# A change to a kernel

A Trainium2 kernel in Tile. Each change is traced through the code before it is run; then its result is given, and at the end why.

## The inputs

From the reference program:

~~~python
D_MODEL = 1024
BATCH = 1
SEQ = 256
DEPTH = 4
GRID_W = 64
CTX_LEN = 256
N_MIXERS = 3
D_FF = 4 * D_MODEL
EPS = 1e-6
GLA_HEADS = 4
GLA_KEY_DIM = D_MODEL // 2
GLA_VAL_DIM = D_MODEL
GLA_DK = GLA_KEY_DIM // GLA_HEADS
GLA_DV = GLA_VAL_DIM // GLA_HEADS
GLA_RANK = 16
GLA_TAU = 16.0
GLA_CHUNK = 64
CONV_WIDTH = 31
CONV_PAD = CONV_WIDTH // 2
ATTN_HEAD_DIM = 64
ATTN_Q_HEADS = D_MODEL // ATTN_HEAD_DIM
ATTN_KV_HEADS = 4
ATTN_GROUP = ATTN_Q_HEADS // ATTN_KV_HEADS
ATTN_Q_DIM = ATTN_Q_HEADS * ATTN_HEAD_DIM
ATTN_KV_DIM = ATTN_KV_HEADS * ATTN_HEAD_DIM
ATTN_BLOCK = 128
ATTN_SCALE = ATTN_HEAD_DIM ** -0.5
ROPE_THETA = 10000.0
N_GLA = (DEPTH + 2) // 3
N_CONV = (DEPTH + 1) // 3
N_ATTN = DEPTH // 3
kernel_name = "hybrid_gla_conformer_gqa_dit_trunk"
_drawn_inputs = setup_inputs
def setup_inputs(seed: int = 0) -> dict:
    key = jax.random.key(seed)
    ks = iter(jax.random.split(key, 40))
    D = D_MODEL
    def nrm(shape, scale):
        return jax.random.normal(next(ks), shape, jnp.float32) * scale
    return {
        "x": nrm((BATCH, SEQ, D), 1.0),
        "c": nrm((BATCH, D), 1.0),
        "ctx": nrm((BATCH, CTX_LEN, D), 1.0),
        "c_ctx": nrm((D,), 1.0),
        "w_mod": nrm((DEPTH, D, 6 * D), 0.5 * D ** -0.5),
        "b_mod": nrm((DEPTH, 6 * D), 0.01),
        "g_norm_mix": 1.0 + nrm((DEPTH, D), 0.02),
        "g_norm_mlp": 1.0 + nrm((DEPTH, D), 0.02),
        "w_mlp_in": nrm((DEPTH, D, D_FF), D ** -0.5),
        "w_mlp_out": nrm((DEPTH, D_FF, D), D_FF ** -0.5),
        "gla_w_in": nrm((N_GLA, D, 2 * GLA_KEY_DIM + 2 * GLA_VAL_DIM), D ** -0.5),
        "gla_w_g1": nrm((N_GLA, 2, D, GLA_RANK), D ** -0.5),
        "gla_w_g2": nrm((N_GLA, 2, GLA_RANK, GLA_KEY_DIM), GLA_RANK ** -0.5),
        "gla_b_g": nrm((N_GLA, 2, GLA_KEY_DIM), 0.1),
        "gla_g_head": 1.0 + nrm((N_GLA, GLA_DV), 0.02),
        "gla_w_out": nrm((N_GLA, GLA_VAL_DIM, D), GLA_VAL_DIM ** -0.5),
        "conv_w_pw1": nrm((N_CONV, D, 2 * D), D ** -0.5),
        "conv_b_pw1": nrm((N_CONV, 2 * D), 0.01),
        "conv_w_dw": nrm((N_CONV, CONV_WIDTH, D), CONV_WIDTH ** -0.5),
        "conv_b_dw": nrm((N_CONV, D), 0.01),
        "conv_ln_g": 1.0 + nrm((N_CONV, D), 0.02),
        "conv_ln_b": nrm((N_CONV, D), 0.01),
        "conv_w_pw2": nrm((N_CONV, D, D), D ** -0.5),
        "conv_b_pw2": nrm((N_CONV, D), 0.01),
        "attn_w_qkv": nrm((N_ATTN, D, ATTN_Q_DIM + 2 * ATTN_KV_DIM), D ** -0.5),
        "attn_g_q": 1.0 + nrm((N_ATTN, ATTN_HEAD_DIM), 0.02),
        "attn_g_k": 1.0 + nrm((N_ATTN, ATTN_HEAD_DIM), 0.02),
        "attn_w_out": nrm((N_ATTN, ATTN_Q_DIM, D), ATTN_Q_DIM ** -0.5),
    }
def setup_inputs(seed=0):
    import zlib
    import numpy as np
    out = dict(_drawn_inputs(seed))
    spreads = {}
    factors = {'g_norm_mix': 5.015,
     'g_norm_mlp': 3.285,
     'gla_b_g': 4.385,
     'gla_g_head': 8.0,
     'conv_b_pw1': 48.187,
     'conv_b_dw': 40.055,
     'conv_ln_g': 52.841,
     'conv_ln_b': 200.0,
     'conv_b_pw2': 64.0,
     'attn_g_q': 27.93,
     'attn_g_k': 31.069}
    for name, (base, spread) in spreads.items():
        noise = np.random.default_rng([zlib.crc32(name.encode()), seed]).standard_normal(out[name].shape)
        drawn = base * np.exp(spread * noise) if base else spread * noise
        out[name] = __import__('jax').numpy.asarray(drawn.astype(out[name].dtype))
    for name, factor in factors.items():
        out[name] = (out[name] * factor).astype(out[name].dtype)
    return out
~~~

## The kernel

This version passes the check below.

~~~python
from contextlib import ExitStack
import concourse.bass as bass
import concourse.tile as tile
from concourse import mybir
from concourse._compat import with_exitstack
F32 = mybir.dt.float32
FR = mybir.dt.float32r
U8 = mybir.dt.uint8
ACTF = mybir.ActivationFunctionType
ALU = mybir.AluOpType
AX = mybir.AxisListType
P = 128
D = 1024
KD = 8
T = 512
N_CTX = 256
EPS = 1e-6
CH = 64
TAPS = 31
PAD = 15
HEAD_SCALE = 128.0 ** -0.5
ATT_SCALE = 0.125
TAU = 16.0
EXP_LN = "natural_log_exp_and_others"
C_GMIX, C_GMLP, C_BMOD = 0, 32, 64
C_BG = C_BMOD + 192
C_GH = C_BG + 16
C_BPW1 = C_GH + 4
C_BDW = C_BPW1 + 16
C_LNG = C_BDW + 8
C_LNB = C_LNG + 8
C_BPW2 = C_LNB + 8
C_TAP = C_BPW2 + 8
N_PAR = C_TAP + 8 * TAPS
N_BANK = {"pj": 3, "ox": 1, "w": 2, "nr": 1, "md": 1}
N_BUF = {"raw": 3, "whi": 4, "wlo": 4, "mod": 3}
PE_CONV = (5, 6, 7)
DVE_TAPS = 11
RATE = (1.5, 0.5, 0.7, 0.5, 0.9, 0.5, 0.5, 0.0)
N_ST = 50
TAIL = 3
LAG = 2
CONV_ORDER = (0, 1, 2, 3, 4, 5, 6, 7)
@with_exitstack
def kernel_body(ctx: ExitStack, tc: tile.TileContext, io, out, depth=8):
    nc = tc.nc
    cst = ctx.enter_context(tc.tile_pool(name="cst", bufs=1))
    wp = ctx.enter_context(tc.tile_pool(name="wp", bufs=1))
    ap_ = ctx.enter_context(tc.tile_pool(name="acts", bufs=1))
    sm = ctx.enter_context(tc.tile_pool(name="small", bufs=1))
    pp = ctx.enter_context(tc.tile_pool(name="pp", bufs=1, space=bass.MemoryType.PSUM))
    act = nc.scalar.activation
    stt = nc.vector.scalar_tensor_tensor
    tt = nc.vector.tensor_tensor
    ts = nc.vector.tensor_scalar
    mm = nc.tensor.matmul
    def table_exp():
        tc.keep_in_program_order(nc.scalar.preload_act_table_set(EXP_LN))
    def bank(name, tag):
        return pp.tile([P, T], F32, tag=tag, name=name, bufs=N_BANK[tag])
    turn = [0]
    def dense(name="ps"):
        turn[0] += 1
        return bank(name, ("pj", "pj", "pj", "ox")[turn[0] % 4])
    def tmp(name="tmp", w=T):
        return ap_.tile([P, w], F32, tag="tmp", name=name, bufs=4)
    def st(name="st", dt=F32):
        return ap_.tile([P, T], dt, tag="st", name=name, bufs=N_ST)
    hd = st
    x = cst.tile([P, KD, T], F32, name="x")
    cs = cst.tile([P, KD, 32], F32, name="cs")
    par = cst.tile([P, N_PAR], F32, name="par")
    ident = cst.tile([P, P], F32, name="ident")
    ident_r = cst.tile([P, P], FR, name="ident_r")
    ones = cst.tile([P, 1], F32, name="ones")
    avg = cst.tile([P, P], F32, name="avg")
    eps = cst.tile([P, 1], F32, name="eps")
    upper = cst.tile([P, CH], U8, name="upper")
    twice = cst.tile([P, P], F32, name="twice")
    modt = [cst.tile([P, 48, 2], F32, name=f"mod{i}") for i in range(4)]
    amix = [cst.tile([P, 8, 2], F32, name=f"amix{i}") for i in range(4)]
    amlp = [cst.tile([P, 8, 2], F32, name=f"amlp{i}") for i in range(4)]
    nc.sync.dma_start(out=cs, in_=io["cs"])
    nc.sync.dma_start(out=par, in_=io["par"])
    nc.sync.dma_start(out=ident, in_=io["ident"])
    def load_x():
        for k in range(KD):
            nc.sync.dma_start(out=x[:, k], in_=io["xt"][k])
    nc.vector.tensor_copy(out=ident_r, in_=ident)
    nc.vector.memset(ones, 1.0)
    nc.vector.memset(avg, 1.0 / P)
    nc.vector.memset(eps, EPS)
    nc.vector.tensor_scalar(out=twice, in0=ident, scalar1=1.0, scalar2=None, op0=ALU.add)
    act(out=cs, in_=cs, func=ACTF.Silu)
    table_exp()
    def load_late():
        up = sm.tile([P, CH], F32, tag="up", name="up")
        nc.sync.dma_start(out=up, in_=io["upper"])
        nc.vector.tensor_copy(out=upper, in_=up)
    fill = []
    rate = [1]
    owed = [0.0]
    def filler():
        owed[0] += rate[0]
        while owed[0] >= 1.0 and fill:
            owed[0] -= 1.0
            fill.pop(0)()
    def drain():
        while fill:
            fill.pop(0)()
    def unit(ap):
        raw = wp.tile([P, 1024], F32, tag="raw", name="raw", bufs=N_BUF["raw"])
        nc.sync.dma_start(out=raw, in_=ap)
        hi = wp.tile([P, 1024], FR, tag="whi", name="whi", bufs=N_BUF["whi"])
        act(out=hi, in_=raw, func=ACTF.Copy)
        lo = wp.tile([P, 1024], FR, tag="wlo", name="wlo", bufs=N_BUF["wlo"])
        tt(out=lo, in0=raw, in1=hi.bitcast(F32), op=ALU.subtract)
        return hi, lo
    def split(src, alloc, cols=slice(0, T)):
        hi = alloc(name="hi", dt=FR)
        act(out=hi[:, cols], in_=src, func=ACTF.Copy)
        lo = alloc(name="lo", dt=FR)
        tt(out=lo[:, cols], in0=src, in1=hi.bitcast(F32)[:, cols], op=ALU.subtract)
        return hi, lo
    htile = st
    def half(z):
        return slice(z * N_CTX, z * N_CTX + N_CTX)
    def span(zs):
        return slice(half(zs[0]).start, half(zs[-1]).stop)
    def mm3(o, w, wsl, a, cols, first, last):
        wh, wl = w
        ah, al = a
        mm(out=o, lhsT=wh[:, wsl], rhs=ah[:, cols], start=first, stop=False)
        mm(out=o, lhsT=wh[:, wsl], rhs=al[:, cols], start=False, stop=False)
        mm(out=o, lhsT=wl[:, wsl], rhs=ah[:, cols], start=False, stop=last)
    def project(srcs, acts, streams, done, first=3, extra=0, tail=0, apart=False, then=None):
        cols = span(streams)
        parts = [half(z) for z in streams] if apart else [cols]
        n = 0
        while n < len(srcs) - tail:
            many = first if n == 0 else 1
            group = list(range(n, min(n + many + (extra if n == 0 else 0), len(srcs))))
            n += len(group)
            ws = [unit(srcs[m]) for m in group]
            ps = [dense() for _ in group]
            for c in (parts if group[0] == 0 else [cols]):
                for some in [list(zip(ws, ps))[:many]] + [[wp_] for wp_ in list(zip(ws, ps))[many:]]:
                    for k in range(KD):
                        for w, p in some:
                            mm3(p[:, c], w, slice(k * P, k * P + P), acts[k], c, k == 0, k == KD - 1)
            for m, p in zip(group, ps):
                done(m, p, streams)
                filler()
        group = list(range(n, len(srcs)))
        ws = [unit(srcs[m]) for m in group]
        ps = [dense() for _ in group]
        for z in streams:
            for m, w, p in zip(group, ws, ps):
                for k in range(KD):
                    mm3(p[:, half(z)], w, slice(k * P, k * P + P), acts[k], half(z), k == 0, k == KD - 1)
                done(m, p, (z,))
            if then is not None:
                then(z)
        for _ in group:
            filler()
    def project_tm(srcs, acts, parts, done, between=lambda z: None):
        ps, ws = {}, []
        for z, tiles in enumerate(parts):
            between(z)
            ps.update({t: dense() for t in tiles})
            for kk in range(4):
                if z == 0:
                    ws.append(unit(srcs[kk]))
                wh, wl = ws[kk]
                for t in tiles:
                    tok = slice(t * P, t * P + P)
                    for i in range(2):
                        k = 2 * kk + i
                        ah, al = acts[k]
                        sl = slice(i * T, i * T + T)
                        mm(out=ps[t], lhsT=ah[:, tok], rhs=wh[:, sl], start=k == 0, stop=False)
                        mm(out=ps[t], lhsT=al[:, tok], rhs=wh[:, sl], start=False, stop=False)
                        mm(out=ps[t], lhsT=ah[:, tok], rhs=wl[:, sl], start=False, stop=k == KD - 1)
                if z == 0:
                    filler()
        done(ps)
    staging = ("mod", "raw", "whi", "wlo")
    def mod_chunk(i, b, n, k, got, tag):
        if n == 0 and k == 0:
            got["ps"] = bank("modps", "md")
        ps = got["ps"]
        raw = wp.tile([P, 1024], F32, tag=tag, name="modraw", bufs=N_BUF[tag])
        nc.sync.dma_start(out=raw, in_=io["w_mod"][i, b, n, k])
        for j in range(4):
            mm(out=ps[32 * j:32 * j + 32, 256 * n:256 * n + 256], lhsT=cs[:, k],
               rhs=raw[:, j * 256:j * 256 + 256], start=k == 0, stop=k == KD - 1)
    def mod_end(i, b, got):
        sb = tmp("modsb")
        act(out=sb, in_=got["ps"], func=ACTF.Copy)
        pt = bank("modpt", "w")
        for q in range(4):
            nc.tensor.transpose(pt[:, q * P:q * P + P], sb[:, q * P:q * P + P], ident)
        v = pt.rearrange("p (q j r) -> p j q r", q=4, j=4)
        for j in range(4):
            o = 16 * b + 4 * j
            tt(out=modt[i][:, o:o + 4, :], in0=v[:, j, :, 0:2],
               in1=par[:, C_BMOD + 48 * i + o:C_BMOD + 48 * i + o + 4].unsqueeze(2).to_broadcast([P, 4, 2]),
               op=ALU.add)
        if b == 0:
            mod_gain(amix[i], i, 1, C_GMIX)
        if b == 2:
            mod_gain(amlp[i], i, 4, C_GMLP)
    def mod_steps(i, blocks=(0, 1, 2), tags=("mod",)):
        steps = []
        for b in blocks:
            got = {}
            for n in range(2):
                for k in range(KD):
                    tag = tags[len(steps) % len(tags)]
                    steps.append(lambda b=b, n=n, k=k, got=got, tag=tag: mod_chunk(i, b, n, k, got, tag))
            last = steps.pop()
            steps.append(lambda last=last, b=b, got=got: (last(), mod_end(i, b, got)))
        return steps
    def mod_gain(dst, i, chunk, gcol):
        stt(out=dst, in0=modt[i][:, 8 * chunk:8 * chunk + 8, :], scalar=1.0,
            in1=par[:, gcol + 8 * i:gcol + 8 * i + 8].unsqueeze(2).to_broadcast([P, 8, 2]),
            op0=ALU.add, op1=ALU.mult)
    def rsqrt(src, n, scale, var=None):
        v = sm.tile([P, 64], F32, tag="rs_v", name="rs_v", bufs=2)[:, 0:n]
        ts(out=v, in0=src, scalar1=scale, scalar2=EPS, op0=ALU.mult, op1=ALU.add)
        r = sm.tile([P, 64], F32, tag="rs_r", name="rs_r", bufs=3)[:, 0:n]
        act(out=r, in_=v, func=ACTF.Ln)
        act(out=r, in_=r, func=ACTF.Exp, scale=-0.5)
        a = sm.tile([P, 64], F32, tag="rs_a", name="rs_a", bufs=2)[:, 0:n]
        tt(out=a, in0=r, in1=r, op=ALU.mult)
        stt(out=a, in0=a, scalar=-0.5, in1=v, op0=ALU.mult, op1=ALU.mult)
        stt(out=r, in0=a, scalar=1.5, in1=r, op0=ALU.add, op1=ALU.mult)
        return r
    def spread(cols, blocks, tag="nr"):
        ps = bank("rows", tag)
        for n, b in enumerate(blocks):
            mm(out=ps[:, b * P:b * P + P], lhsT=cols[:, n:n + 1].to_broadcast([P, P]), rhs=ident,
               start=True, stop=True)
        return ps
    def sums(srcs, blocks):
        ps = bank("sums", "w")
        for n, b in enumerate(blocks):
            for q, s in enumerate(srcs):
                mm(out=ps[:, n:n + 1], lhsT=s[:, b * P:b * P + P], rhs=ones,
                   start=q == 0, stop=q == len(srcs) - 1)
        return ps
    squares = {}
    def square(k, zs):
        c = span(zs)
        if k == 0:
            squares["acc"] = st("acc")
        sq = squares["acc"] if k == 0 else tmp("sq")
        act(out=sq[:, c], in_=x[:, k, c], func=ACTF.Square)
        if 0 < k < KD - 1:
            tt(out=squares["acc"][:, c], in0=squares["acc"][:, c], in1=sq[:, c], op=ALU.add)
        if k == KD - 1:
            for z in zs:
                squares[z] = sq
    def norm_rows(z, tag="nr"):
        blocks = (2 * z, 2 * z + 1)
        s = sums([squares["acc"], squares[z]], blocks)
        return spread(rsqrt(s[:, 0:2], 2, 1.0 / D), blocks, tag)
    def norm(gain, shift, h, z, rs):
        c = half(z)
        for k in range(KD):
            hi, lo = h[k]
            u = tmp("u")
            sh = shift[:, k, z:z + 1]
            stt(out=u[:, c], in0=x[:, k, c], scalar=gain[:, k, z:z + 1], in1=rs[:, c],
                op0=ALU.mult, op1=ALU.mult)
            act(out=hi[:, c], in_=u[:, c], func=ACTF.Identity, bias=sh)
            stt(out=lo[:, c], in0=u[:, c], scalar=sh, in1=hi.bitcast(F32)[:, c],
                op0=ALU.add, op1=ALU.subtract)
    nxt = {}
    def normed(n, z, rs=None):
        i = n // 2
        if "h" not in nxt:
            nxt["h"] = [(htile("hhi", FR), htile("hlo", FR)) for _ in range(KD)]
        rs = norm_rows(z) if rs is None else rs
        if n % 2 == 0:
            norm(amix[i], modt[i][:, 0:8], nxt["h"], z, rs)
        else:
            norm(amlp[i], modt[i][:, 24:32], nxt["h"], z, rs)
    def out_project(n, srcs, acts, streams, gate, bias=None, **kw):
        def done(m, p, zs):
            if bias is not None:
                c = span(zs)
                t = tmp("biased")
                act(out=t[:, c], in_=p[:, c], func=ACTF.Identity, bias=bias[:, m:m + 1])
                p = t
            residual(m, p, gate, zs)
            if n + 1 < depth:
                square(m, zs)
        then = (lambda z: normed(n + 1, z)) if n + 1 < depth else (lambda z: None)
        project(srcs, acts, streams, done, tail=TAIL, then=then, **kw)
    def residual(m, src, gate, streams):
        for z in streams:
            c = half(z)
            stt(out=x[:, m, c], in0=src[:, c], scalar=gate[:, m, z:z + 1], in1=x[:, m, c],
                op0=ALU.mult, op1=ALU.add)
    def mlp(i, streams=(0, 1)):
        cols = span(streams)
        h = nxt.pop("h")
        gate = modt[i][:, 40:48]
        s_of = {}
        def g_in(g):
            def done(m, p, zs):
                r = tmp("relu")
                act(out=r[:, cols], in_=p[:, cols], func=ACTF.Relu)
                s = tmp("sq")
                tt(out=s[:, cols], in0=r[:, cols], in1=r[:, cols], op=ALU.mult)
                s_of[g, m] = split(s[:, cols], st, cols)
            project([io["w_mlp_in"][i, 8 * g + m] for m in range(8)], h, streams, done,
                    first=3 if g == 0 else 1, apart=g == 0)
        def g_out(g):
            srcs, acts = [io["w_mlp_out"][i, 8 * g + m] for m in range(8)], [s_of[g, k] for k in range(8)]
            if g < 3:
                project(srcs, acts, streams, lambda m, p, zs: residual(m, p, gate, zs), first=1)
            else:
                out_project(2 * i + 1, srcs, acts, streams, gate, first=1)
        g_in(0)
        for g in range(1, 4):
            g_in(g)
            g_out(g - 1)
        g_out(3)
    def gla(i, j, last):
        h = nxt.pop("h")
        qz = (1,) if last else (0, 1)
        qs = slice(half(qz[0]).start, T)
        q0 = qs.start
        oblk = (2, 3) if last else (0, 1, 2, 3)
        graw = wp.tile([P, 1024], F32, tag="raw", name="graw", bufs=N_BUF["raw"])
        nc.sync.dma_start(out=graw, in_=io["gla_g1"][j])
        gw = [split(graw[:, T * n:T * n + T], st) for n in range(2)]
        zp = bank("z1", "w")
        turn[0] = 1
        def low_rank(z):
            for k in range(KD):
                w = [g[:, k % 4 * P:k % 4 * P + P] for g in gw[k // 4]]
                a = [v_[:, half(z)] for v_ in h[k]]
                mm(out=zp[:, half(z)], lhsT=w[0], rhs=a[0], start=k == 0, stop=False)
                mm(out=zp[:, half(z)], lhsT=w[0], rhs=a[1], start=False, stop=False)
                mm(out=zp[:, half(z)], lhsT=w[1], rhs=a[0], start=False, stop=k == KD - 1)
        v = {}
        def v_group(cg):
            def done(ps):
                for t in range(4):
                    v[t, cg] = st("v")
                    act(out=v[t, cg], in_=ps[t], func=ACTF.Copy)
            srcs = [io["gla_v"][j, cg, kk] for kk in range(4)]
            if cg == 0:
                project_tm(srcs, h, [(0, 1), (2, 3)], done, low_rank)
            else:
                project_tm(srcs, h, [range(4)], done)
        lg = {}
        g2w, g2l = unit(io["g2w"][j])
        nc.vector.tensor_copy(out=g2w[64:P], in_=g2l[64:P])
        mask = st("mask")
        nc.vector.memset(mask, 1.0)
        nc.vector.memset(mask.rearrange("p (c t) -> p c t", t=CH)[:, :, 0:1], 0.0)
        def gates(d):
            zs = [bank("zg", tag) for tag in ("w", "w", "nr", "ox")]
            for hh, ps in enumerate(zs):
                m = 4 * d + hh
                mm(out=ps, lhsT=g2w[:, m * P:m * P + P], rhs=z1, start=True, stop=True)
            for hh, ps in enumerate(zs):
                bg = par[:, C_BG + 8 * j + 4 * d + hh:C_BG + 8 * j + 4 * d + hh + 1]
                a = tmp("ga")
                act(out=a, in_=ps, func=ACTF.Abs, bias=bg)
                m = tmp("gm")
                ts(out=m, in0=ps, scalar1=bg, scalar2=0.0, op0=ALU.add, op1=ALU.min)
                act(out=a, in_=a, func=ACTF.Exp, scale=-1.0)
                act(out=a, in_=a, func=ACTF.Ln, bias=1.0)
                tt(out=m, in0=m, in1=a, op=ALU.subtract)
                b = st("lg")
                rev = slice(None) if d == 0 else slice(None, None, -1)
                nc.vector.tensor_tensor_scan(out=b[:, rev], data0=mask, data1=m[:, rev], initial=0.0,
                                             op0=ALU.mult, op1=ALU.add)
                lg[d, hh] = b
        qk = {}
        def qk_head(hh):
            def dq(m, p, zs):
                qk["q", hh] = p
            def dk(m, p, zs):
                qk["k", hh] = p
            project([io["gla_q"][j, hh]], h, qz, dq, first=1)
            project([io["gla_k"][j, hh]], h, (0, 1), dk, first=1)
        rt = {}
        def r_tiles(ms):
            def done(n, p, zs):
                rt[ms[n]] = st("r")
                act(out=rt[ms[n]][:, qs], in_=p[:, qs], func=ACTF.Silu)
            project([io["gla_r"][j, m] for m in ms], h, qz, done, first=1)
            table_exp()
        y_of = {}
        def prep(hh):
            qp_, kp_ = qk["q", hh], qk["k", hh]
            dirs = []
            for d in range(2):
                b = lg[d, hh]
                e = hd("e")
                act(out=e, in_=b, func=ACTF.Exp, scale=1.0 / TAU)
                act(out=b, in_=b, func=ACTF.Exp, scale=-1.0 / TAU)
                ev = e.rearrange("p (c t) -> p c t", t=CH)
                el = ev[:, :, CH - 1:CH] if d == 0 else ev[:, :, 0:1]
                eb = sm.tile([P, 8, 1], F32, tag="eb", name="eb", bufs=4)
                nc.vector.tensor_copy(out=eb, in_=el)
                dec = sm.tile([P, 4], F32, tag="dec", name="dec", bufs=4)
                tt(out=dec, in0=eb[:, 0::2, 0], in1=eb[:, 1::2, 0], op=ALU.mult)
                qb = hd("qb")
                stt(out=qb[:, qs], in0=qp_[:, qs], scalar=HEAD_SCALE, in1=e[:, qs], op0=ALU.mult, op1=ALU.mult)
                kb = hd("kb")
                tt(out=kb, in0=kp_, in1=b, op=ALU.mult)
                kd = hd("kd")
                tt(out=kd.rearrange("p (c t) -> p c t", t=CH), in0=kb.rearrange("p (c t) -> p c t", t=CH),
                   in1=eb.to_broadcast([P, 8, CH]), op=ALU.mult)
                c1, c2 = (0, 1) if d == 0 else (1, 0)
                def half(tl, c, lo=0):
                    return tl.rearrange("p (b c t) -> p b c t", c=2, t=CH)[:, lo:, c]
                qx = e
                o0 = q0 // P
                ebv = eb.rearrange("p (b c) o -> p b c o", c=2)
                act(out=half(qx, c1, o0), in_=half(qb, c1, o0), func=ACTF.Copy)
                tt(out=half(qx, c2, o0), in0=half(qb, c2, o0),
                   in1=ebv[:, o0:, c1].to_broadcast([P, 4 - o0, CH]), op=ALU.mult)
                kx = b
                act(out=half(kx, c2), in_=half(kd, c2), func=ACTF.Copy)
                tt(out=half(kx, c1), in0=half(kd, c1), in1=ebv[:, :, c2].to_broadcast([P, 4, CH]), op=ALU.mult)
                order = (0, 1, 2, 3) if d == 0 else (1, 0, 3, 2)
                pt = bank("kxT", "w")
                for n, bl in enumerate(order[:3]):
                    nc.tensor.transpose(pt[:, n * P:n * P + P], kx[:, bl * P:bl * P + P], ident)
                kt = st("kt")
                act(out=kt[:, 0:3 * P], in_=pt[:, 0:3 * P], func=ACTF.Copy)
                states = {}
                prev = None
                for n, bl in enumerate(order[:3]):
                    ps = bank("sps", "w")
                    mm(out=ps[:, 0:256], lhsT=kt[:, n * P:n * P + P],
                       rhs=v[bl, hh // 2][:, 256 * (hh % 2):256 * (hh % 2) + 256], start=True, stop=True)
                    s = ap_.tile([P, 256], F32, tag="state", name="state", bufs=12)
                    if prev is None:
                        nc.vector.tensor_copy(out=s, in_=ps[:, 0:256])
                    else:
                        stt(out=s, in0=prev, scalar=dec[:, bl:bl + 1], in1=ps[:, 0:256],
                            op0=ALU.mult, op1=ALU.add)
                    prev = s
                    states[order[n + 1]] = s
                dirs.append((qb, kb, kd, qx, states))
            dirs_of[hh] = dirs
        dirs_of, o_of = {}, {}
        def core(hh):
            dirs = dirs_of.pop(hh)
            op = [bank("o0", "nr"), bank("o1", "md")]
            for bl in oblk:
                a_ps = bank("a", "w")
                t0 = bl * P
                lo_, hi_ = slice(t0, t0 + CH), slice(t0 + CH, t0 + P)
                (qf, kf, kdf, qxf, sf), (qr, kr, kdr, qxr, sr) = dirs
                for w, o0 in ((lo_, 0), (hi_, CH)):
                    mm(out=a_ps[o0:o0 + CH, o0:o0 + CH], lhsT=kf[:, w], rhs=qf[:, w], start=True, stop=True)
                    mm(out=a_ps[o0:o0 + CH, P:P + CH], lhsT=kr[:, w], rhs=qr[:, w], start=True, stop=True)
                mm(out=a_ps[0:CH, CH:P], lhsT=kdf[:, lo_], rhs=qf[:, hi_], start=True, stop=True)
                mm(out=a_ps[CH:P, 0:CH], lhsT=kdr[:, hi_], rhs=qr[:, lo_], start=True, stop=True)
                a = ap_.tile([P, P], F32, tag="a", name="a", bufs=2)
                tt(out=a, in0=a_ps[:, 0:P], in1=twice, op=ALU.mult)
                for o0 in (0, CH):
                    w = slice(o0, o0 + CH)
                    nc.vector.copy_predicated(out=a[w, w], mask=upper[w], data=a_ps[w, P:P + CH])
                for eh in range(2):
                    o = op[eh][:, t0:t0 + P]
                    sl = slice(P * eh, P * eh + P)
                    hs = sf.get(bl), sr.get(bl)
                    seq = [(v[bl, hh // 2][:, 256 * (hh % 2) + P * eh:256 * (hh % 2) + P * eh + P], a)]
                    if hs[0] is not None:
                        seq.append((hs[0][:, sl], qxf[:, t0:t0 + P]))
                    if hs[1] is not None:
                        seq.append((hs[1][:, sl], qxr[:, t0:t0 + P]))
                    for n, (l_, r_) in enumerate(seq):
                        mm(out=o, lhsT=l_, rhs=r_, start=n == 0, stop=n == len(seq) - 1)
            o_of[hh] = [st("o"), st("o")]
            for eh in range(2):
                act(out=o_of[hh][eh][:, qs], in_=op[eh][:, qs], func=ACTF.Copy)
        def finish(hh):
            op = o_of.pop(hh)
            sqs = []
            for eh in range(2):
                sq = tmp("osq")
                act(out=sq[:, qs], in_=op[eh][:, qs], func=ACTF.Square)
                sqs.append(sq)
            s = sums(sqs, oblk)
            rs = spread(rsqrt(s[:, 0:len(oblk)], len(oblk), 1.0 / 256), oblk, "w")
            for eh in range(2):
                r = rt[2 * hh + eh]
                tt(out=r[:, qs], in0=r[:, qs], in1=rs[:, qs], op=ALU.mult)
                y = tmp("y")
                stt(out=y[:, qs], in0=op[eh][:, qs], scalar=par[:, C_GH + 2 * j + eh:C_GH + 2 * j + eh + 1],
                    in1=r[:, qs], op0=ALU.mult, op1=ALU.mult)
                y_of[2 * hh + eh] = split(y[:, qs], htile, qs)
        v_group(0)
        z1 = st("z1", FR)
        act(out=z1, in_=zp, func=ACTF.Copy)
        for o in (32, 96):
            tt(out=z1[o:o + 32], in0=zp[o:o + 32], in1=z1.bitcast(F32)[o:o + 32], op=ALU.subtract)
        gates(0)
        gates(1)
        v_group(1)
        r_tiles([0, 1, 2, 3])
        qk_head(0)
        prep(0)
        qk_head(1)
        drain()
        for hh in range(4):
            if hh < 3:
                prep(hh + 1)
            core(hh)
            if hh < 2:
                qk_head(hh + 2)
            if hh == 1:
                r_tiles([4, 5, 6, 7])
            finish(hh)
        out_project(2 * i, [io["gla_out"][j, m] for m in range(8)], [y_of[k] for k in range(8)], qz,
                    modt[i][:, 16:24])
    def conv(i):
        h = nxt.pop("h")
        cv = {}
        def glu(c):
            got = {}
            def done(n, p, zs):
                if n == 0:
                    got["a"] = p
                else:
                    sg = tmp("sg")
                    act(out=sg, in_=p, func=ACTF.Sigmoid, bias=par[:, C_BPW1 + 8 + c:C_BPW1 + 9 + c])
                    u = st("u")
                    stt(out=u, in0=got["a"], scalar=par[:, C_BPW1 + c:C_BPW1 + c + 1], in1=sg,
                        op0=ALU.add, op1=ALU.mult)
                    got["u"] = u
            project([io["conv_pw1"][c], io["conv_pw1"][8 + c]], h, (0, 1), done, first=2,
                    apart=c == CONV_ORDER[0])
            return got["u"]
        taps = [PAD] + [w for w in range(TAPS) if w != PAD]
        def spans(w):
            s = w - PAD
            return max(0, -s), min(N_CTX, N_CTX - s), s
        def depthwise(c, u):
            bdw = par[:, C_BDW + c:C_BDW + c + 1]
            u3 = u.rearrange("p (z t) -> p z t", z=2)
            got = {}
            def tap(w):
                return par[:, C_TAP + c * TAPS + w:C_TAP + c * TAPS + w + 1]
            def on_pe(n, w):
                if n == 0:
                    got["ps"] = bank("cvps", "w")
                dg = sm.tile([P, P], F32, tag="dg", name="dg", bufs=4)
                nc.gpsimd.tensor_scalar(out=dg, in0=ident, scalar1=tap(w), scalar2=None, op0=ALU.mult)
                lo, hi, s = spans(w)
                mm(out=got["ps"].rearrange("p (z t) -> p z t", z=2)[:, :, lo:hi], lhsT=dg,
                   rhs=u3[:, :, lo + s:hi + s], start=n == 0, stop=n == TAPS - 1)
                if n == TAPS - 1:
                    cv[c] = st("cv")
                    act(out=cv[c], in_=got["ps"], func=ACTF.Identity, bias=bdw)
            def on_dve(n, w):
                lo, hi, s = spans(w)
                if n == 0:
                    cv[c] = st("cv")
                    ts(out=cv[c], in0=u, scalar1=tap(w), scalar2=bdw, op0=ALU.mult, op1=ALU.add)
                else:
                    a3 = cv[c].rearrange("p (z t) -> p z t", z=2)
                    stt(out=a3[:, :, lo:hi], in0=u3[:, :, lo + s:hi + s], scalar=tap(w), in1=a3[:, :, lo:hi],
                        op0=ALU.mult, op1=ALU.add)
            f = on_pe if c in PE_CONV else on_dve
            return [lambda n=n, w=w: f(n, w) for n, w in enumerate(taps)]
        us = {}
        todo = []
        for n, c in enumerate(CONV_ORDER):
            us[c] = glu(c)
            todo += depthwise(c, us[c]) if c not in PE_CONV else []
            for _ in range(DVE_TAPS if n else 0):
                if todo:
                    todo.pop(0)()
        table_exp()
        pe_todo = [f for c in PE_CONV for f in depthwise(c, us[c])]
        while todo or pe_todo:
            for q in (todo, pe_todo):
                if q:
                    q.pop(0)()
        ps = bank("mean0", "nr")
        mm(out=ps, lhsT=avg, rhs=cv[CONV_ORDER[0]], start=True, stop=True)
        m0 = st("m0")
        act(out=m0, in_=ps, func=ACTF.Copy)
        sps = bank("lnsum", "pj")
        for n, c in enumerate(CONV_ORDER):
            tt(out=cv[c], in0=cv[c], in1=m0, op=ALU.subtract)
            sq = tmp("lnsq")
            act(out=sq, in_=cv[c], func=ACTF.Square)
            us[c] = sq
            for b in range(4):
                mm(out=sps[:, b:b + 1], lhsT=cv[c][:, b * P:b * P + P], rhs=ones,
                   start=n == 0 and b == 0, stop=n == 7 and b == 3)
            if n == 0:
                sq_acc = st("sq_acc")
                nc.vector.tensor_copy(out=sq_acc, in_=sq)
            else:
                tt(out=sq_acc, in0=sq_acc, in1=sq, op=ALU.add)
        s2 = sums([sq_acc], range(4))
        mean = sm.tile([P, 4], F32, tag="ln_m", name="ln_m")
        ts(out=mean, in0=sps[:, 0:4], scalar1=1.0 / D, scalar2=None, op0=ALU.mult)
        var = sm.tile([P, 4], F32, tag="ln_v", name="ln_v")
        tt(out=var, in0=mean, in1=mean, op=ALU.mult)
        stt(out=var, in0=s2[:, 0:4], scalar=1.0 / D, in1=var, op0=ALU.mult, op1=ALU.subtract)
        r = rsqrt(var, 4, 1.0)
        tt(out=mean, in0=mean, in1=r, op=ALU.mult)
        rs = spread(r, range(4))
        ms = spread(mean, range(4), "ox")
        y = []
        for c in range(KD):
            tt(out=cv[c], in0=cv[c], in1=rs, op=ALU.mult)
            tt(out=cv[c], in0=cv[c], in1=ms, op=ALU.subtract)
            act(out=cv[c], in_=cv[c], func=ACTF.Silu, scale=par[:, C_LNG + c:C_LNG + c + 1],
                bias=par[:, C_LNB + c:C_LNB + c + 1])
            y.append(split(cv[c], htile))
        table_exp()
        out_project(2 * i, [io["conv_pw2"][m] for m in range(8)], y, (0, 1), modt[i][:, 16:24],
                    bias=par[:, C_BPW2:C_BPW2 + 8])
    def attn(i):
        h = nxt.pop("h")
        gqk = sm.tile([P, 2, 64], F32, name="gqk")
        nc.sync.dma_start(out=gqk, in_=io["gqk"])
        rope = sm.tile([P, 2, 2, 32], F32, name="rope")
        nc.sync.dma_start(out=rope, in_=io["rope"])
        ropeg = st("ropeg").rearrange("p (x a t e) -> p x a t e", x=2, a=2, t=2)
        for a in range(2):
            for t in range(2):
                for hf in range(2):
                    o, w = slice(32 * hf, 32 * hf + 32), slice(32 - 32 * hf, 64 - 32 * hf)
                    tt(out=ropeg[:, 0, a, t, o], in0=gqk[:, a, o], in1=rope[:, 0, t], op=ALU.mult)
                    stt(out=ropeg[:, 1, a, t, o], in0=gqk[:, a, w], scalar=-1.0 if hf == 0 else 1.0,
                        in1=rope[:, 1, t], op0=ALU.mult, op1=ALU.mult)
        q2, k2, kl = {}, [st("k2", FR) for _ in range(4)], [st("kl", FR) for _ in range(4)]
        vt = {}
        def heads(src, a, n, t, r):
            q = tmp("qh")[:, 0:n * 64]
            q3 = q.rearrange("p (h e) -> p h e", e=64)
            tt(out=q3, in0=src.rearrange("p (h e) -> p h e", e=64), in1=r.unsqueeze(2).to_broadcast([P, n, 64]),
               op=ALU.mult)
            if t < 2:
                tt(out=q3, in0=q3, in1=gqk[:, a].unsqueeze(1).to_broadcast([P, n, 64]), op=ALU.mult)
                return q3
            w = tmp("qw")[:, 0:n * 64]
            w3 = w.rearrange("p (h e) -> p h e", e=64)
            for hf in range(2):
                o, s = slice(32 * hf, 32 * hf + 32), slice(32 - 32 * hf, 64 - 32 * hf)
                tt(out=w3[:, :, o], in0=q3[:, :, s],
                   in1=ropeg[:, 1, a, t - 2, o].unsqueeze(1).to_broadcast([P, n, 32]), op=ALU.mult)
            tt(out=q3, in0=q3, in1=ropeg[:, 0, a, t - 2].unsqueeze(1).to_broadcast([P, n, 64]), op=ALU.mult)
            tt(out=q, in0=q, in1=w, op=ALU.add)
            return q3
        def rstd(src, n):
            ss = sm.tile([P, 32], F32, tag="ss", name="ss", bufs=2)[:, 0:4 * n]
            for t in range(4):
                sq = tmp("qsq")[:, 0:n * 64]
                act(out=sq, in_=src[t][:, 0:n * 64], func=ACTF.Square)
                nc.vector.tensor_reduce(out=ss[:, t * n:t * n + n], in_=sq.rearrange("p (h e) -> p h e", e=64),
                                        axis=AX.X, op=ALU.add)
            return rsqrt(ss, 4 * n, 1.0 / 64)
        def to_sbuf(ps):
            c = {}
            for t in range(4):
                c[t] = st("qkv")
                act(out=c[t], in_=ps[t], func=ACTF.Copy)
            return c
        def turned(src, name):
            tp = pp.tile([P, T], FR, tag="w", name=name, bufs=N_BANK["w"])
            for c in range(4):
                nc.tensor.transpose(tp[:, c * P:c * P + P], src[:, c * P:c * P + P], ident_r)
            return tp
        def done_kv(ps):
            src = to_sbuf(ps)
            r = rstd(src, 4)
            for t in range(4):
                vt[t] = ap_.tile([P, 256], F32, tag="state", name="vt", bufs=12)
                nc.vector.tensor_copy(out=vt[t], in_=src[t][:, 256:512])
                kn = heads(src[t][:, 0:256], 1, 4, t, r[:, t * 4:t * 4 + 4]).unsqueeze(2)
                hi, lo = st("khi", FR), st("klo", FR)
                for z in range(2):
                    def dup(v):
                        return v.rearrange("p (h z e) -> p h z e", z=2, e=64)[:, :, z:z + 1]
                    act(out=dup(hi), in_=kn, func=ACTF.Copy)
                    tt(out=dup(lo), in0=kn, in1=dup(hi.bitcast(F32)), op=ALU.subtract)
                for src_, dst in ((hi, k2), (lo, kl)):
                    tp = turned(src_, "kT")
                    for c in range(4):
                        evac(dst[c][:, t * P:t * P + P], tp[:, c * P:c * P + P])
        def done_q(cg):
            def done(ps):
                src = to_sbuf(ps)
                r = rstd(src, 8)
                for t in range(4):
                    qn = heads(src[t], 0, 8, t, r[:, t * 8:t * 8 + 8])
                    for g in range(2):
                        q = st("q2t", FR)
                        q4 = q.rearrange("p (h z e) -> p h z e", z=2, e=64)
                        act(out=q4[:, :, 0], in_=qn[:, 4 * g:4 * g + 4], func=ACTF.Copy)
                        tt(out=q4[:, :, 1], in0=qn[:, 4 * g:4 * g + 4], in1=q4.bitcast(F32)[:, :, 0],
                           op=ALU.subtract)
                        tp = turned(q, "qT")
                        q2[2 * cg + g, t] = st("q2", FR) if cg == 0 else htile("q2", FR)
                        evac(q2[2 * cg + g, t], tp)
            return done
        ev = [0]
        def evac(dst, src):
            ev[0] += 1
            if ev[0] % 2:
                act(out=dst, in_=src, func=ACTF.Copy)
            else:
                nc.vector.tensor_copy(out=dst, in_=src)
        project_tm([io["attn_qkv"][2, kk] for kk in range(4)], h, [(0, 1), (2, 3)], done_kv)
        for cg in range(2):
            project_tm([io["attn_qkv"][cg, kk] for kk in range(4)], h, [range(4)], done_q(cg))
        y = []
        def scores(hp, t):
            nk = 2 if t < 2 else 4
            kv = hp // 2
            sc = [dense("sc"), dense("sc")]
            for b in range(2):
                q = q2[kv, t][:, (2 * (hp % 2) + b) * P:(2 * (hp % 2) + b) * P + P]
                mm(out=sc[b][:, 0:nk * P], lhsT=q, rhs=k2[kv][:, 0:nk * P], start=True, stop=False)
                mm(out=sc[b][:, 0:nk * P], lhsT=q[0:64], rhs=kl[kv][0:64, 0:nk * P], start=False, stop=True)
            ps = []
            for b in range(2):
                s = sc[b][:, 0:nk * P]
                mx = sm.tile([P, 1], F32, tag="mx", name="mx", bufs=8)
                nc.vector.tensor_reduce(out=mx, in_=s, axis=AX.X, op=ALU.max)
                ts(out=mx, in0=mx, scalar1=-ATT_SCALE, scalar2=None, op0=ALU.mult)
                p = st("p")[:, 0:nk * P]
                den = sm.tile([P, 1], F32, tag="den", name="den", bufs=8)
                act(out=p, in_=s, func=ACTF.Exp, scale=ATT_SCALE, bias=mx, accum_out=den)
                nc.vector.reciprocal(out=den, in_=den)
                ts(out=p, in0=p, scalar1=den, scalar2=None, op0=ALU.mult)
                ps.append(p)
            return ps
        def values(ps, hp, t, o):
            nk = 2 if t < 2 else 4
            kv = hp // 2
            pts = []
            for p in ps:
                tp = bank("pTp", "w")
                for c in range(nk):
                    nc.tensor.transpose(tp[:, c * P:c * P + P], p[:, c * P:c * P + P], ident)
                pT = st("pT")
                evac(pT[:, 0:nk * P], tp[:, 0:nk * P])
                pts.append(pT)
            for c in range(nk):
                for b in range(2):
                    mm(out=o[64 * b:64 * b + 64, t * P:t * P + P], lhsT=vt[c][:, kv * 64:kv * 64 + 64],
                       rhs=pts[b][:, c * P:c * P + P], start=c == 0, stop=c == nk - 1)
        pend = []
        def second(hp, t, o, ps):
            values(ps, hp, t, o)
            if t == 1:
                y.append(split(o, htile if hp < 4 else st))
        for hp in range(8):
            o = bank("o", ("nr", "md")[hp % 2])
            for t in (2, 3, 0, 1):
                pend.append((hp, t, o, scores(hp, t)))
                if len(pend) > LAG:
                    second(*pend.pop(0))
        while pend:
            second(*pend.pop(0))
        out_project(2 * i, [io["attn_out"][m] for m in range(8)], y, (0, 1), modt[i][:, 16:24])
    start = mod_steps(0, (0,), staging)
    for f in start[:4]:
        f()
    load_x()
    for k in range(KD):
        square(k, (0, 1))
    rows = [norm_rows(0), norm_rows(1, "ox")]
    for f in start[4:]:
        f()
    for z in range(2):
        normed(0, z, rows[z])
    load_late()
    steps = [
        lambda: gla(0, 0, False), lambda: mlp(0), lambda: conv(1), lambda: mlp(1),
        lambda: attn(2), lambda: mlp(2), lambda: gla(3, 1, True), lambda: mlp(3, (1,)),
    ]
    for n in range(depth):
        if n == 0:
            fill.extend(mod_steps(0, (1, 2)))
        if n in (1, 3, 5) and depth > n + 1:
            fill.extend(mod_steps((n + 1) // 2))
        rate[0] = RATE[n]
        steps[n]()
        if n % 2 == 0:
            drain()
    for k in range(KD):
        nc.sync.dma_start(out=out[k], in_=x[:, k, N_CTX:T] if depth == 8 else x[:, k])
def layout(inputs):
    import numpy as np
    f = {k: np.asarray(v) for k, v in inputs.items()}
    assert all(v.dtype == np.float32 for v in f.values())
    def units(w):
        k, m = w.shape
        return w.reshape(k // 1024, 8, P, m // P, P).transpose(0, 3, 2, 1, 4).reshape(-1, P, 1024)
    def units_tm(w):
        return w.reshape(4, 2, P, -1, T).transpose(3, 0, 2, 1, 4).reshape(-1, 4, P, 1024)
    def cols(v):
        return v.reshape(-1, P).T
    a = {}
    xt = np.concatenate([f["ctx"][0], f["x"][0]], axis=0).T
    a["xt"] = xt.reshape(KD, P, T)
    cs = np.zeros((P, KD, 32), np.float32)
    cs[:, :, 0] = f["c_ctx"].reshape(KD, P).T
    cs[:, :, 1] = f["c"].reshape(KD, P).T
    a["cs"] = cs
    taps = f["conv_w_dw"][0].reshape(TAPS, KD, P).transpose(2, 1, 0).reshape(P, KD * TAPS)
    a["par"] = np.concatenate(
        [cols(f[n]) for n in ("g_norm_mix", "g_norm_mlp", "b_mod", "gla_b_g", "gla_g_head", "conv_b_pw1",
                              "conv_b_dw", "conv_ln_g", "conv_ln_b", "conv_b_pw2")] + [taps], axis=1)
    a["ident"] = np.eye(P, dtype=np.float32)
    jj, ii = np.meshgrid(np.arange(P) % CH, np.arange(CH), indexing="ij")
    a["upper"] = (jj > ii).astype(np.float32)
    a["w_mod"] = f["w_mod"].reshape(4, KD, P, 3, 4, 2, 256).transpose(0, 3, 5, 1, 2, 4, 6).reshape(4, 3, 2, KD, P, 1024)
    a["w_mlp_in"] = np.stack([units(w) for w in f["w_mlp_in"]])
    a["w_mlp_out"] = np.stack([units(w) for w in f["w_mlp_out"]])
    w = f["gla_w_in"]
    a["gla_q"] = np.stack([units(w[j, :, 0:512]) for j in range(2)])
    a["gla_k"] = np.stack([units(w[j, :, 512:1024]) for j in range(2)])
    a["gla_v"] = np.stack([units_tm(w[j, :, 1024:2048]) for j in range(2)])
    a["gla_r"] = np.stack([units(w[j, :, 2048:3072]) for j in range(2)])
    a["gla_out"] = np.stack([units(w) for w in f["gla_w_out"]])
    g1 = f["gla_w_g1"].reshape(2, 2, KD, P, 16).transpose(0, 3, 2, 1, 4).reshape(2, P, KD, 1, 32)
    a["gla_g1"] = np.broadcast_to(g1, (2, P, KD, 4, 32)).reshape(2, P, 1024)
    g2 = np.zeros((2, 4, 2, 16, 2, 4, P), np.float32)
    for d in range(2):
        g2[:, :, d, :, d] = f["gla_w_g2"][:, d].reshape(2, 1, 16, 4, P)
    a["g2w"] = g2.reshape(2, P, 1024)
    a["conv_pw1"] = units(f["conv_w_pw1"][0])
    a["conv_pw2"] = units(f["conv_w_pw2"][0])
    a["attn_qkv"] = units_tm(f["attn_w_qkv"][0])
    a["attn_out"] = units(f["attn_w_out"][0])
    a["gqk"] = np.broadcast_to(np.stack([f["attn_g_q"][0], f["attn_g_k"][0]])[None], (P, 2, 64))
    inv = np.float32(10000.0) ** (-np.arange(16, dtype=np.float32) / np.float32(16))
    pos = np.arange(256)
    ang = np.concatenate([(pos // 64).astype(np.float32)[:, None] * inv,
                          (pos % 64).astype(np.float32)[:, None] * inv], axis=-1)
    a["rope"] = np.stack([np.cos(ang), np.sin(ang)]).astype(np.float32).reshape(2, 2, P, 32).transpose(2, 0, 1, 3)
    return {k: np.ascontiguousarray(v) for k, v in a.items()}
def kernel(**inputs):
    import numpy as np
    import concourse.bacc as bacc
    from concourse.bass_utils import run_bass_kernel_spmd
    arrays = layout(inputs)
    nc = bacc.Bacc("TRN2", target_bir_lowering=False, num_devices=1)
    io = {k: nc.dram_tensor(f"in_{k}", v.shape, mybir.dt.from_np(v.dtype), kind="ExternalInput").ap()
          for k, v in arrays.items()}
    out = nc.dram_tensor("out_xt", (KD, P, 256), F32, kind="ExternalOutput").ap()
    with tile.TileContext(nc) as tc:
        kernel_body(tc, io, out)
    r = run_bass_kernel_spmd(nc, [{f"in_{k}": v for k, v in arrays.items()}], core_ids=[0])
    return np.ascontiguousarray(r.results[0]["out_xt"].reshape(1024, 256).T).reshape(1, 256, 1024)
~~~

## The check

Each version is built for the chip and then run in the instruction-level simulator with its race detector on. The run must end, and the outputs must be finite and agree with the reference within bounds. A version can fail by a data race, a semaphore race, a deadlock, NaN or inf, wrong values, a read of memory that it has not written, or a refusal by the build. The simulator fills memory that was never written with NaN and refuses most reads of bytes that still belong to an earlier tile. Tile gives a tile its slot at its first write; tiles of one tag take their slots in the order in which the code first writes them, while other ready work may be reordered; a deadlock over slots is found when the kernel is built. The race detector takes semaphore waits and drains, with what follows from them, as order. Queue order serves between TensorE's matmuls and transposes, except in the row-tile case below; on another engine it does not order a compute instruction's write after an earlier compute instruction's read, whatever the distance. It also counts as data races, when nothing orders them, two engines on one PSUM bank and 32-partition quadrant, reads included; two matmuls from different row tiles of one tiling mode into one bank and quadrant; and two Pool instructions in which different Q7 cores both read or both write the same 16 partitions, the cores being counted from each operand's start partition. A wait on an engine's compute instruction covers its earlier compute instructions. Most reads of SBUF or PSUM bytes last written under another tensor's name are refused, padding included.

## Change 1, to the kernel above

~~~diff
--- before.py
+++ after.py
@@ -36,8 +36,8 @@
 N_BUF = {"raw": 3, "whi": 4, "wlo": 4, "mod": 3}
 PE_CONV = (5, 6, 7)
 DVE_TAPS = 11
-RATE = (1.5, 0.5, 0.7, 0.5, 0.9, 0.5, 0.5, 0.0)
-N_ST = 50
+RATE = (1.5, 0.75, 0.0, 0.75, 0.0, 0.75, 0.0, 0.0)
+N_ST = 45
 TAIL = 3
 LAG = 2
 CONV_ORDER = (0, 1, 2, 3, 4, 5, 6, 7)
@@ -74,6 +74,7 @@
     ident_r = cst.tile([P, P], FR, name="ident_r")
     ones = cst.tile([P, 1], F32, name="ones")
     avg = cst.tile([P, P], F32, name="avg")
+    pick = cst.tile([P, 2, 32], F32, name="pick")
     eps = cst.tile([P, 1], F32, name="eps")
     upper = cst.tile([P, CH], U8, name="upper")
     twice = cst.tile([P, P], F32, name="twice")
@@ -90,6 +91,9 @@
     nc.vector.memset(ones, 1.0)
     nc.vector.memset(avg, 1.0 / P)
     nc.vector.memset(eps, EPS)
+    nc.vector.memset(pick, 0.0)
+    for z in range(2):
+        nc.vector.memset(pick[:, z, z:z + 1], 1.0)
     nc.vector.tensor_scalar(out=twice, in0=ident, scalar1=1.0, scalar2=None, op0=ALU.add)
     act(out=cs, in_=cs, func=ACTF.Silu)
     table_exp()
@@ -194,6 +198,24 @@
         for j in range(4):
             mm(out=ps[32 * j:32 * j + 32, 256 * n:256 * n + 256], lhsT=cs[:, k],
                rhs=raw[:, j * 256:j * 256 + 256], start=k == 0, stop=k == KD - 1)
+    def mod_sum(i, b, n, k, got):
+        raw = wp.tile([P, 1024], F32, tag="mod", name="modraw", bufs=N_BUF["mod"])
+        nc.sync.dma_start(out=raw, in_=io["w_mod"][i, b, n, k])
+        if k == 0:
+            got["acc"] = [wp.tile([P, 1024], F32, tag="macc", name="macc", bufs=2) for _ in range(2)]
+        for z, acc in enumerate(got["acc"]):
+            c = cs[:, k, z:z + 1]
+            if k == 0:
+                ts(out=acc, in0=raw, scalar1=c, scalar2=None, op0=ALU.mult)
+            else:
+                stt(out=acc, in0=raw, scalar=c, in1=acc, op0=ALU.mult, op1=ALU.add)
+        if k == KD - 1:
+            if n == 0:
+                got["ps"] = bank("modps", "md")
+            for j in range(4):
+                for z, acc in enumerate(got["acc"]):
+                    mm(out=got["ps"][32 * j:32 * j + 32, 256 * n:256 * n + 256], lhsT=pick[:, z],
+                       rhs=acc[:, j * 256:j * 256 + 256], start=z == 0, stop=z == 1)
     def mod_end(i, b, got):
         sb = tmp("modsb")
         act(out=sb, in_=got["ps"], func=ACTF.Copy)
@@ -210,14 +232,17 @@
             mod_gain(amix[i], i, 1, C_GMIX)
         if b == 2:
             mod_gain(amlp[i], i, 4, C_GMLP)
-    def mod_steps(i, blocks=(0, 1, 2), tags=("mod",)):
+    def mod_steps(i, blocks=(0, 1, 2), tags=("mod",), dve=False):
         steps = []
         for b in blocks:
             got = {}
             for n in range(2):
                 for k in range(KD):
                     tag = tags[len(steps) % len(tags)]
-                    steps.append(lambda b=b, n=n, k=k, got=got, tag=tag: mod_chunk(i, b, n, k, got, tag))
+                    if dve:
+                        steps.append(lambda b=b, n=n, k=k, got=got: mod_sum(i, b, n, k, got))
+                    else:
+                        steps.append(lambda b=b, n=n, k=k, got=got, tag=tag: mod_chunk(i, b, n, k, got, tag))
             last = steps.pop()
             steps.append(lambda last=last, b=b, got=got: (last(), mod_end(i, b, got)))
         return steps
@@ -794,7 +819,7 @@
         if n == 0:
             fill.extend(mod_steps(0, (1, 2)))
         if n in (1, 3, 5) and depth > n + 1:
-            fill.extend(mod_steps((n + 1) // 2))
+            fill.extend(mod_steps((n + 1) // 2, dve=True))
         rate[0] = RATE[n]
         steps[n]()
         if n % 2 == 0:
~~~

### Trace

1. The diff in order.
   - `RATE` becomes `(1.5, 0.75, 0.0, 0.75, 0.0, 0.75, 0.0, 0.0)`. It sets how many fill steps each `filler()` call pops.
   - `N_ST` goes from 50 to 45. It is the slot count of tag "st", and `hd` and `htile` are the same allocator.
   - `pick` [128, 2, 32] F32 joins the constants, with three VectorE memsets.
   - `mod_sum` is new: tag "mod" for the load, tag "macc" (2 slots of 4 KiB), bank "md".
   - `mod_steps` gets `dve`, which selects `mod_sum` in place of `mod_chunk`.
   - The main loop passes `dve=True` for n = 1, 3, 5.

2. Space: "st" loses 5 × 2048 = 10240 bytes per partition, "macc" adds 8192 and `pick` adds 256. The total falls by 1792 bytes, so the space check closes.

3. `pick`: who writes its bytes before the matmuls? `memset(pick, 0.0)` writes all 64 columns, then `pick[:, z, z:z + 1]` sets (0,0) and (1,1) to 1.0. The overlapping writes are on one tile, so the tracked write-after-write orders them. Every byte is written under this name at the start.

4. `mod_sum` values, n = 0.
   - At k = 0, `ts(out=acc, in0=raw, scalar1=c, ...)` writes the whole 1024 columns of both accumulators. At k = 1..7, `stt` adds `raw*c` in place. The scalar `cs[:, k, z:z + 1]` is an fp32 [128, 1] operand, legal on VectorE.
   - At k = 7, j = 0..3, the z = 0 matmul with `start` puts the partition sum in row 32j and zero in the 31 rows beside it. The z = 1 matmul adds into row 32j+1.
   - `mod_end` reads `v[:, j, :, 0:2]`, the two rows that `mod_chunk` also filled. The same sum results, in another order.

5. PSUM flags: does a `start` destroy another group? The Trainium skill's PSUM page says that `first_mm` clears bits over the bank for the written quadrants, and not the data. Each j has its own quadrant, and its z = 0, 1 pair is adjacent. At n = 1 the bits are cleared again, but columns 0..255 are already complete and only their data is needed. The suspicion closes there.

6. Fill timing: could "md" stay open into `core` or `attn`, which also use that single slot?
   - `mlp` makes 8 `project` calls with 8 `filler()` calls each, 64 in all; 64 × 0.75 = 48 steps, exactly 3 × 2 × 8. Credit carried from n = 0 only makes the pops earlier.
   - The last three calls follow `then(z)`, which runs `normed(n + 1, z)`. It needs `amix` and `modt[:, 0:8]` from block 0, the first 16 steps, long popped.
   - The group therefore ends inside the MLP, where nothing else takes "md".

7. "macc" has two slots. The pair of n = 0 is last read by the k = 7 matmuls, and the pair of n = 1 is first written after them in code order. The two slots are enough.

8. `N_ST = 45`: how many "st" tiles are live inside `gla(0, 0, False)`?
   - h: `(htile("hhi", FR), htile("hlo", FR))` for 8 k gives 16.
   - `gw` (4) ends with `low_rank`; `mask` and `z1` end with `gates(1)`.
   - `v[t, cg]`: 8. `lg[d, hh]`: 8. `r_tiles([0, 1, 2, 3])`: 4.
   - Before `prep(0)` the live count is 16 + 8 + 8 + 4 = 36.

9. `prep(0)`, d = 0: `e`, `qb`, `kb`, `kd` bring 40. `kt` is written after the transposes have read `kx`, which is `lg[0, 0]`, so that slot can be freed, and `kt` itself ends with the state matmuls, leaving 39. For d = 1, `kd` reaches 43 and the end is 42. `dirs` keeps `qb`, `kb`, `kd` and `qx` (the tile `e`) for both directions, 8 tiles. The check sum is 16 + 8 + 6 + 4 + 8 = 42.

10. `prep(1)` comes next among the "st" writers, because `qk_head(1)` writes only PSUM and the fill steps use no "st". For d = 0, `e` is the 43rd, `qb` the 44th, `kb` the 45th, and `kd` would be the 46th. In the old version the count went on to 49 at the d = 1 `kd`, which fits 50. With 45 slots, `kd` must wait for one of the 45 to be released.

11. Can reordered work release one?
   - h: `qk_head(3)` and `r_tiles([4, 5, 6, 7])` still read all 16. `qk_head(0)` and `qk_head(1)` hold the dense banks (3 of "pj", 1 of "ox"); `qk_head(2)` can reuse the first pair, but `qk_head(3)` needs the banks of `qk_head(1)`, which are read to the end by `prep(1)`.
   - `v` serves `prep(1)` and later heads. `lg[0, 1]` is `kx`, whose rewrite reads `kd`. The other `lg` tiles wait for `prep(1)` d = 1 and the later heads.
   - `r` serves `finish(0)` and `finish(1)`, after `core(0)`.
   - The three new tiles `e`, `qb`, `kb` are still needed by `core(1)`.
   - This leaves the 8 tiles of `dirs_of[0]`, last read by `core(0)`.

12. Could `core(0)` move ahead of `kd`? Its data does not depend on `prep(1)`. Its first matmuls write `a_ps = bank("a", "w")`, though, and tag "w" is first written in code order. The `prep(1)` tiles `bank("kxT", "w")` and `bank("sps", "w")` precede it for both directions. The first write of `kxT` transposes `kx`, computed from `kd`. So `a_ps` waits for `kxT`, `kxT` for `kd`, `kd` for a slot, and the slot for the reads that `core(0)` makes after `a_ps`. The `qx` matmuls into `op` come after the `a` product in the same accumulation group, so they give no way out.

13. The cycle in step 12 involves no timing: the slot count and the tag orders force it on every schedule. It occurs in the first mixer, before any `mod_sum` is reached. The arithmetic and bank use of the new modulation path show no fault. The forecast is a deadlock over "st" slots at `kd` of `prep(1)`, found when the kernel is built.

Verdict before the run: it deadlocks (chance of passing: 4 in 100).

### Result

The version deadlocked.

~~~text
DeadlockException: Deadlock detected!
Tile dg_6279 (needed by I-6280, InstTensorScalarPtr from kernel.py::586) is waiting for a slot of tag 'dg' (without tag= or offset=, a tile's tag is its name) of pool 'small' (bufs=4); all of that tag's slots are held by dg_6263, dg_6267, dg_6271, dg_6275.
Tile kd_1342 (needed by I-1343, InstTensorTensor from kernel.py::445) is waiting for a slot of tag 'st' of pool 'acts' (bufs=45); all of that tag's slots are held by e_1121, e_1156, e_1331, hhi_279, hhi_281, hhi_283, hhi_285, hhi_287, hhi_289, hhi_291, hhi_293, hlo_280, hlo_282, hlo_284, hlo_286, hlo_288, hlo_290, hlo_292, hlo_294, kb_1130, kb_1165, kb_1340, kd_1132, kd_1167, lg_628, lg_637, lg_646, lg_672, lg_681, lg_690, qb_1128, qb_1163, qb_1338, r_1025, r_891, r_930, r_975, v_592, v_594, v_596, v_598, v_852, v_854, v_856, v_858.
Tile ps_1720 (needed by I-1721, InstMatmult from kernel.py::137) is waiting for a slot of tag 'pj' of pool 'pp' (bufs=3); all of that tag's slots are held by ps_1197, ps_1234, ps_1477.
Tile whi_1844 (needed by I-1845, InstActivation from kernel.py::119) is waiting for a slot of tag 'whi' (without tag= or offset=, a tile's tag is its name) of pool 'wp' (bufs=4); all of that tag's slots are held by whi_1716, whi_1747, whi_1778, whi_1811.
Tile ps_1815 (needed by I-1816, InstMatmult from kernel.py::137) is waiting for a slot of tag 'ox' of pool 'pp' (bufs=1); all of that tag's slots are held by ps_1508.
Tile raw_2248 (needed by I-2249, InstDMACopy from kernel.py::117) is waiting for a slot of tag 'raw' (without tag= or offset=, a tile's tag is its name) of pool 'wp' (bufs=3); all of that tag's slots are held by raw_1842, raw_1875, raw_2242.
Tile macc_2940 (needed by I-2942, InstTensorScalarPtr from kernel.py::209) is waiting for a slot of tag 'macc' (without tag= or offset=, a tile's tag is its name) of pool 'wp' (bufs=2); all of that tag's slots are held by macc_2897, macc_2898.
[cut]
~~~

## Trying a fix

Step 10 found it and steps 11 and 12 closed the cycle: the message's kd_1342 waits at kernel.py::445 with all 45 "st" slots held, among them e_1331, qb_1338 and kb_1340 of prep(1) and the eight dirs_of[0] tiles. N_ST = 45 set it off. A repair needs 49 slots within the space; "state" is idle in mlp and can hold the accumulators.

~~~diff
--- before.py
+++ after.py
@@ -38,5 +38,5 @@
 DVE_TAPS = 11
 RATE = (1.5, 0.75, 0.0, 0.75, 0.0, 0.75, 0.0, 0.0)
-N_ST = 45
+N_ST = 49
 TAIL = 3
 LAG = 2
@@ -203,18 +203,21 @@
         nc.sync.dma_start(out=raw, in_=io["w_mod"][i, b, n, k])
         if k == 0:
-            got["acc"] = [wp.tile([P, 1024], F32, tag="macc", name="macc", bufs=2) for _ in range(2)]
-        for z, acc in enumerate(got["acc"]):
+            got["acc"] = [[ap_.tile([P, 256], F32, tag="state", name="macc", bufs=12) for _ in range(4)]
+                          for _ in range(2)]
+        for z, accs in enumerate(got["acc"]):
             c = cs[:, k, z:z + 1]
-            if k == 0:
-                ts(out=acc, in0=raw, scalar1=c, scalar2=None, op0=ALU.mult)
-            else:
-                stt(out=acc, in0=raw, scalar=c, in1=acc, op0=ALU.mult, op1=ALU.add)
+            for j, acc in enumerate(accs):
+                part = raw[:, j * 256:j * 256 + 256]
+                if k == 0:
+                    ts(out=acc, in0=part, scalar1=c, scalar2=None, op0=ALU.mult)
+                else:
+                    stt(out=acc, in0=part, scalar=c, in1=acc, op0=ALU.mult, op1=ALU.add)
         if k == KD - 1:
             if n == 0:
                 got["ps"] = bank("modps", "md")
             for j in range(4):
-                for z, acc in enumerate(got["acc"]):
+                for z, accs in enumerate(got["acc"]):
                     mm(out=got["ps"][32 * j:32 * j + 32, 256 * n:256 * n + 256], lhsT=pick[:, z],
-                       rhs=acc[:, j * 256:j * 256 + 256], start=z == 0, stop=z == 1)
+                       rhs=accs[j], start=z == 0, stop=z == 1)
     def mod_end(i, b, got):
         sb = tmp("modsb")
~~~

The count peaks at 49 at the d = 1 kd of prep(1) and of prep(2), and at 48 in mlp, so 49 slots suffice. Four more "st" slots add 8192 bytes and dropping "macc" returns 8192. Eight accumulators fit the 12 "state" slots; the next eight wait only for earlier matmuls. The exact fit at 49 and the first real run of mod_sum are the remaining risks. Chance of passing: 85 in 100.

The patched version passed the check.

The run confirms that 49 "st" slots and the accumulators in "state" build and agree with the reference; the patched version was not run on a chip. The patch cures the fault for the check. It gives up the cut to 45 slots and the two wide VectorE operations per step, now eight. "A repair needs 49 slots" holds only while `prep` keeps its tiles and `prep(hh + 1)` stands before `core(hh)`. "the next eight wait only for earlier matmuls": four find free slots.

## Why change 1 failed

The deciding rule comes from the check: a slot is given at first write, and tiles of one tag are first written in code order. So the code that would free "st" slots stays behind an earlier "w" tile, and that tile depends on the waiting one. Before the change, 50 slots held the peak of 49 in `prep(1)`, so the same tag order never closed a cycle.

On a chip. The build stops while the instructions are being ordered, so no program exists and nothing reaches a chip.

The trace in hindsight. Steps 8 to 12 decided it, and their counts recount. One reason in step 10 is false: "`qk_head(1)` writes only PSUM"; its `unit` calls also write the SBUF tags "raw", "whi" and "wlo". None of these is "st", so the count stands. Step 13's "before any `mod_sum` is reached" holds only in code order: the message lists "macc" tiles as holding slots, so the build had already ordered first writes of `mod_sum` when it stalled. The cycle does not depend on that. The first run left the `mod_sum` path untested, since the build stopped. The patched version runs it with the same sums and `pick` matmuls, but with eight narrow accumulators in "state".

To carry over. When a change cuts the slot count of a shared tag, count the live tiles at the worst point, here the next head's `prep` before the earlier head's `core`. Then check whether the code that frees a slot must itself first-write a tile, of this tag or another, after a tile of that same tag that is the waiting tile or depends on it. Space for a new buffer may be found in a tag that is idle in that phase.
